# Two-layer network: sparse attention, gated convolution and mixture-of-experts for prompt and decode

A Trainium2 kernel in raw Bass, and a series of changes to it. Each change is traced through the code, then its result is given.

The kernel runs 256 prompt tokens and 32 sample tokens through an attention layer and a convolution layer, each followed by 32 routed experts with a capacity of 64 rows and extra passes when an expert overflows. Each engine has its own instruction block, and semaphores with counted values order every producer and consumer. One large SBUF tensor, `mem`, is carved into regions that several phases reuse, so `YT` shares the bytes of `XT`, `YA` those of `RELU`, and some of the sample's key and value pages lie over `BM`, `PB` and `COMB`. The tensor engine works into eight PSUM banks, which the scalar and vector engines evacuate. In the expert phase the GpSimd engine gathers rows by index, and the vector engine adds the gated expert rows to the scaled `X` before normalising it.

## The inputs

The reference program's inputs, by name, type and shape:

~~~text
x_prompt: float32 [1, 256, 1024]
x_sample: float32 [8, 4, 1024]
cache_k_a: float32 [1, 20, 128, 8, 64]
cache_v_a: float32 [1, 20, 128, 8, 64]
cache_k_b: float32 [1, 20, 128, 2, 64]
cache_v_b: float32 [1, 20, 128, 2, 64]
cache_k_idx: float32 [1, 20, 128, 64]
state_conv: float32 [1, 8, 2, 1024]
page_table: int32 [8, 2]
rel_bias: float32 [32, 16]
w_attn_in: float32 [1, 1024, 2888]
w_attn_out: float32 [1, 1024, 1024]
w_conv_in: float32 [1, 1024, 3072]
conv_w: float32 [1, 3, 1024]
w_conv_out: float32 [1, 1024, 1024]
w_router_group: float32 [2, 1024, 4]
b_router_group: float32 [2, 4]
w_router_expert: float32 [2, 1024, 32]
b_router_expert: float32 [2, 32]
w_exp_gate: float32 [2, 32, 1024, 512]
w_exp_up: float32 [2, 32, 1024, 512]
w_exp_down: float32 [2, 32, 512, 1024]
ln_g: float32 [2, 2, 1024]
ln_b: float32 [2, 2, 1024]
~~~

## The kernel

This version passes the check below. Parts that the changes do not touch are left out, as marked.

~~~python
import math
from contextlib import ExitStack
import numpy as np
import concourse.bass as bass
from concourse import mybir
F32 = mybir.dt.float32
I32 = mybir.dt.int32
U32 = mybir.dt.uint32
ALU = mybir.AluOpType
ACT = mybir.ActivationFunctionType
AX = mybir.AxisListType
D = 1024
DC = D // 128
SEQ = 256
DEC_B, DEC_T = 8, 4
NS = DEC_B * DEC_T
NTOK = SEQ + NS
TILES = [(0, 128), (128, 128), (256, NS)]
STEPS = (0, 2, 1)
DEPTH = 2
ALPHA = (2 * DEPTH) ** 0.25
EPS = 1e-5
PAST, PAGE = 256, 128
N_PAGES = PAST // PAGE
NK_S = PAST + DEC_T
HD, HA, HB, KVB, HI = 64, 8, 8, 2, 8
HEADS = HA + HB
TOPK_P = 64
TOPK_S = 65
ROUNDS_P = TOPK_P // 8
ROUNDS_S = -(-TOPK_S // 8)
PADS_S = ROUNDS_S * 8 - TOPK_S
IDX_SCALE = 1.0 / math.sqrt(64 * HI)
QK_SCALE = 1.0 / math.sqrt(HD)
NEG, TAKEN = -1e30, -3e38
NE, NG, EPG, FE = 32, 4, 8, 512
FC = FE // 128
CAP = 64
PASSES = -(-NTOK // CAP)
SLOTS = PASSES * NE * CAP
DIST0 = PAST + DEC_T - 1
TABLE_W = 388
W_BLOCKS = [(2304, 512), (2816, 72), (0, 512), (512, 512), (1024, 512), (1536, 512), (2048, 256)]
QA, KA, QB, KB, QI, KI, KBS = 0, 4, 8, 12, 13, 17, 18
PROJ = ([(0, 128 * c, 128, QI + c, None, None) for c in range(4)]
# ... lines 46 to 51 left out
P_KI, P_IDX, P_VA, P_KB, P_END = 5, 8, 18, 24, 27
P_MOBA = 19
PROJ_END = [sum(1 for p in PROJ if p[0] <= k) for k in range(len(W_BLOCKS))]
C_ID, C_TRI, C_ONE, C_IOTA, C_STAY = 0, 128, 256, 384, 512
C_REP, C_PAT, C_HM, C_NEW, C_OH = 512, 768, 832, 840, 904
C_END = C_OH + TABLE_W
# ... lines 58 to 86 left out
def build_in(nc, t, ctx):
    def sem(name):
        return ctx.enter_context(nc.semaphore(name))
    TOTAL = 53200
    mem = ctx.enter_context(nc.sbuf_tensor("mem", [128, TOTAL], F32))
    def region(lo, hi):
        at = [lo]
        def take(*dims):
            n = int(np.prod(dims))
            a = mem[:, at[0]:at[0] + n]
            at[0] += n + n % 2
            assert at[0] <= hi, (lo, hi, at[0])
            names = "abcd"[:len(dims)]
            if len(dims) > 1:
                sizes = {x: d for x, d in zip(names[:-1], dims)}
                a = a.rearrange("p (" + " ".join(names) + ") -> p " + " ".join(names), **sizes)
            return a
        return take
    SLOT = 3 * DC * FE
    S0 = TOTAL - 3 * SLOT
    WORK = 9396
    common = region(0, WORK)
    CST = common(C_STAY)
    X = common(3, D)
    XT = common(DC, NTOK)
    LNP = common(2, D)
    WR = common(DEPTH, DC, NG + NE)
    RBI = common(DEPTH, NG + NE)
    SLOTI, SLOTM, SLOTQ, TOKI, IDXC, FLAG = common(6), common(6), common(6), common(3), common(1), common(2)
    TOKF, IDXG = common(3), common(2)
    ZERO = common(SLOTS // 128)
    NEGH, L8, GT, GATE, EF, RK, QQ, SLOTF = common(1), common(8), common(6), common(6), common(6), common(6), common(6), common(6)
    TOP8, GIX, EIX, GSUM, RR, DEN = common(8), common(8), common(8), common(3), common(3), common(3)
    HOT, HOTK, LG, PEN, RANKT = common(3, NE), common(6, NE), common(NG + NE), common(NG), common(2, NE)
    STATS, MV, VE, RSTD = common(12), common(3, 2), common(3), common(3)
    XT_BANKS, LG_BANKS, RK_BANKS = (5, 6), (0, 4, 2), (7, 1, 3)
    ID, TRI, ONE = CST[:, C_ID:C_ID + 128], CST[:, C_TRI:C_TRI + 128], CST[:, C_ONE:C_ONE + 128]
    IOTA, IOTA_PAIR = CST[:, C_IOTA:C_IOTA + NE], CST[:, C_IOTA:C_IOTA + 2 * CAP]
    slots = [mem[:, S0 + k * SLOT:S0 + (k + 1) * SLOT] for k in range(3)]
    WG = [s[:, 0:4096].rearrange("p (c f) -> p c f", c=DC) for s in slots]
    WU = [s[:, 4096:8192].rearrange("p (c f) -> p c f", c=DC) for s in slots]
    WD = [s[:, 8192:12288].rearrange("p (c n) -> p c n", c=FC) for s in slots]
    slot0 = region(S0, S0 + SLOT)
    WOUT, V, KTOK = slot0(DC, D), slot0(3, 648), slot0(3, 704)
    att = region(S0 + SLOT, TOTAL)
    WIN = [att(DC, 512) for _ in range(3)]
    att_rest = region(S0 + 2 * SLOT, TOTAL)
    QKVT, BM = att_rest(19, NTOK), att_rest(17, 256)
    PB, COMB = att_rest(5, 256), att_rest(4, 256)
    YT = XT
    sample = region(S0 + SLOT, S0 + SLOT + 3 * 4096)
    KRAW = [sample(N_PAGES, 704) for _ in range(2)]
    KTB = [sample(6, NK_S) for _ in range(2)]
    over_bm = region(S0 + 2 * SLOT + 19 * NTOK, TOTAL)
    VRAW = [sample(N_PAGES, 640) for _ in range(2)] + [over_bm(N_PAGES, 640) for _ in range(4)] + [a[:, :, 0:640] for a in KRAW]
    KRAW.append(over_bm(N_PAGES, 704))
    OM = region(S0 + SLOT + 2 * N_PAGES * 704, S0 + 2 * SLOT)(2, 2, 512)
    QAS, QBS, QIS, PT = sample(4, DEC_B, 32), sample(DEC_B, 32), sample(DEC_B, 32), sample(4, 3, 128)
    RIS = [sample(NK_S) for _ in range(2)]
    work = region(WORK, S0)
    PTB, SELM, ACC, RELU = work(2, 2, 128), work(2, 256), work(2, 256), work(4, 256)
    YA = RELU
    SBIAS, SMASK, PS4, SCS = work(2, NK_S), work(NK_S), work(4, NK_S), work(NK_S + PADS_S)
    AC = work(C_END - C_STAY)
    TAB, RB = work(TABLE_W), work(17)
    MX, SUM, RIN = work(32), work(32), work(32)
    SMX, SSUM, SRIN, MX8, WVT, WV, WM, PGT, PN = work(4), work(4), work(4), work(8), work(8), work(2), work(2, 32), work(16), work(4, 32)
    REP, PAT, HM, NEW, OH = (AC[:, a - C_STAY:b - C_STAY] for a, b in (
        (C_REP, C_PAT), (C_PAT, C_HM), (C_HM, C_NEW), (C_NEW, C_OH), (C_OH, C_END)))
    NYO = 4
    moe = region(WORK, S0)
    HID, HT, YO, OHP = moe(2, FE), moe(2, FC, CAP), moe(NYO, D // 2), moe(2, 3, 2 * CAP)
    XROW = moe(2, D)
    XG = XROW[:, 0, :]
    XT2 = XT.rearrange("p c n -> p (c n)")
    XGT = [a.rearrange("p (c n) -> p c n", c=DC) for a in (XT2[:, 0:DC * 2 * CAP], XT2[:, DC * 2 * CAP:2 * DC * 2 * CAP])]
    YG = region(WORK, S0)(4, D)
    WC = [slots[2 * (k // 3)][:, 4096 * (k % 3):4096 * (k % 3 + 1)].rearrange("p (c n) -> p c n", c=DC) for k in range(6)]
    WCO = region(S0 + SLOT, TOTAL)(DC, D)
    ULT = region(S0 + SLOT + 8192, TOTAL)(D)
    cv = region(WORK, S0)
    ZT, UB, HSB, CB = cv(DC, NTOK), cv(2, SEQ + 2 + DEC_B * 6), cv(2, NTOK), cv(2, NTOK)
    behind_yg = region(WORK + 4 * D, S0)
    SCW, SCT, UL = behind_yg(D), behind_yg(DC, 19), behind_yg(DC, 18)
    bank = [ctx.enter_context(nc.psum_tensor(f"bank{i}", [128, 512], F32)) for i in range(8)]
    SHIFTS = 16
    N_BIAS = 128 // SHIFTS + 9
    table_d = nc.dram_tensor("bias_table", [SHIFTS, 17, TABLE_W], F32).ap()
    xrows_d = [nc.dram_tensor(f"x_rows{i}", [NTOK, D], F32).ap() for i in range(DEPTH)]
    slot_tok_d = [nc.dram_tensor(f"slot_token{i}", [SLOTS, 1], I32).ap() for i in range(DEPTH)]
    yslot_d = [nc.dram_tensor(f"slot_out{i}", [NE * CAP, D], F32).ap() for i in range(DEPTH)]
    ymore_d = [nc.dram_tensor(f"slot_more{i}", [SLOTS - NE * CAP, D], F32).ap() for i in range(DEPTH)]
# ... lines 179 to 190 left out
    kt_psum, kt_evac, k_new, q_zero, q_cut, smp_S, smp_Sevac, smp_relu = (
        sem(n) for n in ("kt_psum", "kt_evac", "k_new", "q_zero", "q_cut", "smp_S", "smp_Sevac", "smp_relu"))
    w_psum, w_mat, sc_psum, sc_mask, rep_psum = (sem(n) for n in ("w_psum", "w_mat", "sc_psum", "sc_mask", "rep_psum"))
    smp_scored, smp_exp, smp_p, smp_T, smp_Tevac, smp_O, smp_cut, smp_yT, smp_y = (
        sem("smp_" + n) for n in ("scored", "exp", "p", "T", "Tevac", "O", "cut", "yT", "y"))
    op_psum, ln_stat, ln_rstd, ln_done = (sem(n) for n in ("op_psum", "ln_stat", "ln_rstd", "ln_done"))
    ro_psum, ro_top, ro_exp, ro_hot, ro_rank, ro_slot = (sem("ro_" + n) for n in ("psum", "top", "exp", "hot", "rank", "slot"))
    st_x, zero_set, st_zero = (sem(n) for n in ("st_x", "zero_set", "st_zero"))
    ld_wg = [sem(f"ld_wg{k}") for k in range(3)]
    ld_wu = [sem(f"ld_wu{k}") for k in range(3)]
    ld_wd = [sem(f"ld_wd{k}") for k in range(3)]
    oh_slot, oh_half, oh_ready, ix_psum, ix_ready, xg_T, xg_evac, gu_psum, silu_done, h_done, ht_T, ht_evac, dn_psum, y_evac = (
        sem(n) for n in ("oh_slot", "oh_half", "oh_ready", "ix_psum", "ix_ready", "xg_T", "xg_evac", "gu_psum", "silu_done", "h_done", "ht_T", "ht_evac", "dn_psum", "y_evac"))
    xr_ld = [sem(f"xr_ld{k}") for k in range(2)]
    st_y = [sem(f"st_y{k}") for k in range(NYO)]
    ygath = [sem(f"ygath{k}") for k in range(4)]
    x_alpha, y_used, pe_passed, pool_passed = sem("x_alpha"), sem("y_used"), sem("pe_passed"), sem("pool_passed")
    ld_wc = [sem(f"ld_wc{k}") for k in range(2)]
    cv_in_T, cv_in, cv_psum, cv_h, cv_u, cv_z, cv_lT, cv_lsb = (
        sem("cv_" + n) for n in ("in_T", "in", "psum", "h", "u", "z", "lT", "lsb"))
    more = [{n: sem(f"more{i}_{n}") for n in ("scat", "w", "tok", "gath", "T", "Tevac", "gu", "silu", "h", "hT", "hTe", "dn", "y", "st", "more")} for i in range(DEPTH)]
    def linker(eng, own):
        n = [0]
        def link(ins):
            n[0] += 1
            ins.then_inc(own, 1)
            eng.wait_ge(own, n[0])
        return link
    def wait(eng, s, value):
        if isinstance(value, int) and value <= 0:
            return
        eng.wait_ge(s, value)
    def number(i, u):
        return 6 * i + u
    ORDER = [(2, 1, 0), (0, 2, 1)]
    def slot_of(layer, u):
        return ORDER[layer][u % 3]
    def slot_loads(layer, i, u):
        before = sum(1 for e in range(layer * NE) if slot_of(0, e) == slot_of(layer, u))
        return 16 * (before + 2 * i + u // 3 + 1)
    def store_count(layer, e):
        return 32 * (layer * (NE // NYO) + e // NYO + 1)
    NOWHERE = 4096
    NPAIR = NE // 2
    def row_loads(layer, q):
        return 16 * (layer * (NPAIR // 2) + q // 2 + 1)
    def ygath_count(layer, j):
        return 16 * (layer * (2 if j % 4 < 2 else 1) + j // 4 + 1)
    AHEAD, NP, NSB = 2, 5, 2
    S_BANKS = (0, 1)
    def proj_bank(g):
        return 4 + g % 4 if g < P_MOBA else 6 + g % 2
    pages = "l p t h d -> (l p) t (h d)"
    k_caches = [(t["cache_k_a"].rearrange(pages), 0, 512), (t["cache_k_b"].rearrange(pages), 512, 128),
                (t["cache_k_idx"].rearrange("l p t d -> (l p) t d"), 640, 64)]
    v_caches = [(t["cache_v_a"].rearrange(pages), 0, 512), (t["cache_v_b"].rearrange(pages), 512, 128)]
    n_phys = k_caches[0][0].shape[0]
    def load_batch(eng, b, caches, buf, done):
        for pg in range(N_PAGES):
            page = eng.value_load(PGT[0:1, b * N_PAGES + pg:b * N_PAGES + pg + 1].bitcast(I32), min_val=0, max_val=n_phys - 1)
            for cache, lo, n in caches:
                eng.dma_start(buf[:, pg, lo:lo + n], cache[page]).then_inc(done, 16)
    tiled = "(t p) n -> p t n"
    flat = "l b t h d -> (l b t) (h d)"
# ... lines 255 to 257 left out
    def _(sp):
# ... lines 259 to 288 left out
        for b in range(2, DEC_B):
            wait(sp, kt_psum, 3 * (b - 2))
            if b == 2:
                sp.wait_ge(att_Oevac, HEADS // 2)
            load_batch(sp, b, k_caches, KRAW[b % 3], ld_k[b % 3])
        for b in range(6, DEC_B):
# ... lines 295 to 313 left out
        def experts(layer):
            base = NE * layer
            load_expert(layer, 2)
            sp.wait_ge(ln_done, 6 * layer + 3)
            load_ln(2 * layer + 1)
            load_gate_up(layer, 3)
            for e in range(3, NE):
                if e + 1 < NE:
                    load_gate_up(layer, e + 1)
                load_down(layer, e)
            s = more[layer]
            full = sp.value_load(FLAG[0:1, layer:layer + 1].bitcast(I32), min_val=0, max_val=1)
            with sp.If(full > 0):
                sp.wait_ge(dn_psum, base + NE)
                with sp.Fori(1, PASSES) as r:
                    with sp.Fori(0, NE) as e:
                        sp.wait_ge(s["dn"], (r - 1) * NE + e)
                        sp.dma_start(WG[0], t["w_exp_gate"][layer, e].rearrange("(p c) f -> p c f", c=DC)).then_inc(s["w"], 16)
                        sp.dma_start(WU[0], t["w_exp_up"][layer, e].rearrange("(p c) f -> p c f", c=DC)).then_inc(s["w"], 16)
                        sp.dma_start(WD[0], t["w_exp_down"][layer, e].rearrange("(c p) n -> p c n", p=128)).then_inc(s["w"], 16)
                sp.wait_ge(s["dn"], n_more)
                sp.wait_ge(s["st"], 32 * n_more)
            with sp.Else():
                sp.nop()
# ... lines 338 to 343 left out
        w_cv = t["w_conv_in"][0].rearrange("(c p) n -> p c n", p=128)
        def load_conv(half, parts=range(3)):
            for part in parts:
                lo = part * D + half * 512
                sp.dma_start(WC[3 * half + part], w_cv[:, :, lo:lo + 512]).then_inc(ld_wc[half], 16)
        sp.wait_ge(gu_psum, NE - 2)
        sp.wait_ge(dn_psum, NE - 2)
        load_conv(0, (0, 1))
        for k in range(4):
            sp.wait_ge(ygath[k], ygath_count(0, k + 4 if k < 2 else k))
        load_conv(0, (2,))
        load_conv(1)
# ... lines 356 to 375 left out
    def _(pool):
# ... lines 377 to 389 left out
        def skew(offset, dims):
            return bass.AP(tensor=table_d.tensor, offset=offset, ap=dims)
# ... lines 392 to 394 left out
        for a in range(128 // SHIFTS):
            rows = slice(SHIFTS * a, SHIFTS * (a + 1))
            pool.dma_start(BM[rows], skew(DIST0 - 128 - SHIFTS * a, [[pitch - 1, SHIFTS], [TABLE_W, 17], [1, 256]])).then_inc(ld_bias, 16)
        for q in range(4):
            for g in range(2):
# ... lines 400 to 403 left out
        for u in range(2 * HB):
# ... lines 405 to 408 left out
            pool.wait_ge(sel_ready, qt + 1)
            wait(pool, att_scored, 2 * HA + u - 3)
            nc.gpsimd.tensor_tensor(COMB[:, u % 4, 0:n], BM[:, h, 256 - n:256] if qt == 0 else BM[:, h, 0:n],
                                    SELM[:, qt, 0:n], ALU.add).then_inc(comb_ready, 1)
        for b in range(DEC_B):
# ... lines 414 to 418 left out
            if b == 1:
                pool.wait_ge(ld_pt, 16)
                pool.wait_ge(att_Oevac, HEADS // 2)
                for v in range(2, 6):
                    load_batch(pool, v, v_caches, VRAW[v], ld_v_pool)
# ... lines 424 to 428 left out
        def experts(layer):
# ... lines 430 to 433 left out
            pool.wait_ge(zero_set, 5 + layer)
            pool.wait_ge(st_x, 48 * (layer + 1))
            for q in range(NPAIR):
                Q = NPAIR * layer + q
# ... lines 438 to 470 left out
            for j in range(6):
                i = STEPS[j // 2]
                n, col = TILES[i][1], 2 * i + j % 2
                if j >= 4:
                    pool.wait_ge(y_used, 6 * layer + j - 3)
                with pool.If(full > 0):
                    pool.indirect_dma_start(
# ... lines 478 to 483 left out
                pool.indirect_dma_start(
                    out=YG[0:n, j % 4, :], out_offset=None, in_=yslot_d[layer],
                    in_offset=bass.IndirectOffsetOnAxis(ap=SLOTI[0:n, col:col + 1].bitcast(I32), axis=0),
                    bounds_check=NE * CAP - 1, oob_is_err=False).then_inc(ygath[j % 4], 16)
            rstd(2 * layer + 1)
        rstd(0)
# ... lines 490 to 493 left out
    def _(act):
        def copy(out, in_):
            return nc.scalar.copy(out, in_)
        def silu(out, in_):
            return nc.scalar.activation(out, in_, ACT.Silu)
# ... lines 499 to 501 left out
        def evac_xT(k, steps=range(3)):
            for j in steps:
                lo, n = TILES[STEPS[j]]
                for half in range(2):
                    act.wait_ge(xT_psum, 6 * k + 2 * j + half + 1)
                    copy(XT[:, 4 * half:4 * half + 4, lo:lo + n],
                         bank[XT_BANKS[half]][:, :].rearrange("p (c n) -> p c n", c=4)[:, :, 0:n]).then_inc(xT_evac, 1)
        def route(layer):
            for j, i in enumerate(STEPS):
                lo, rows = TILES[i]
                act.wait_ge(ln_done, 6 * layer + j + 1)
                act.dma_start(xrows_d[layer][lo:lo + rows], X[0:rows, i, :]).then_inc(st_x, 16)
                evac_xT(2 * layer + 1, [j])
                m, n = 3 * layer + j, TILES[i][1]
                act.wait_ge(ro_top, 2 * m + 1)
                nc.scalar.activation(L8[0:n, 0:NG], L8[0:n, 0:NG], ACT.Exp, bias=GT[0:n, 0:1],
                                     accum_out=GSUM[0:n, i:i + 1]).then_inc(ro_exp, 1)
                act.wait_ge(ro_top, 2 * m + 2)
                nc.scalar.activation(RR[0:n, i:i + 1], TOP8[0:n, 1:2], ACT.Exp, bias=GT[0:n, 1:2]).then_inc(ro_exp, 1)
        act.wait_ge(tab_psum, 1)
        copy(TAB[0:17, :], bank[7][0:17, 0:TABLE_W]).then_inc(tab_sb, 1)
        act.wait_ge(tab_sb, 1)
        for lo, n in ((0, 16), (16, 1)):
# ... lines 525 to 527 left out
        def evac_proj(g):
            _, _, n, chunk, tile, col = PROJ[g]
            act.wait_ge(proj_psum, g + 1)
            src = bank[proj_bank(g)]
            if (tile, n) == (2, 512):
                for r in range(4):
                    last = copy(V[0:NS, 2, n // 4 * r:n // 4 * (r + 1)], src[NS * r:NS * r + NS, 0:n // 4])
                last.then_inc(proj_evac, 1)
            elif chunk is None:
                rows = TILES[tile][1]
                copy(V[0:rows, tile, col:col + n], src[0:rows, 0:n]).then_inc(proj_evac, 1)
            elif chunk == KB:
                copy(QKVT[:, KB, :], src[:, 0:NTOK])
                copy(QKVT[0:64, KBS, :], src[64:128, 0:NTOK])
                copy(QKVT[64:128, KBS, :], src[0:64, 0:NTOK]).then_inc(proj_evac, 1)
            elif chunk == KI:
                copy(QKVT[0:64, KI, :], src[0:64, 0:NTOK])
                copy(QKVT[64:128, KI, :], src[0:64, 0:NTOK]).then_inc(proj_evac, 1)
            else:
                copy(QKVT[:, chunk, :], src[:, 0:NTOK]).then_inc(proj_evac, 1)
        def relu_idx(i):
            n = 128 * (i // HI + 1)
            act.wait_ge(idx_psum, i + 1)
            wait(act, idx_acc, i - 3)
            nc.scalar.activation(RELU[:, i % 4, 0:n], bank[i % 4][:, 0:n], ACT.Relu).then_inc(idx_relu, 1)
        def exps(u):
            n = 128 * (u % 2 + 1)
            act.wait_ge(att_scored, u + 1)
            nc.scalar.activation(PB[:, u % NP, 0:n], PB[:, u % NP, 0:n], ACT.Exp, bias=MX[:, u:u + 1], scale=-1.0,
                                 accum_out=SUM[:, u:u + 1]).then_inc(att_exp, 1)
        def evac_T(u):
            act.wait_ge(att_T, u + 1)
            wait(act, att_O, u - 1)
            copy(PTB[:, u % 2, 0:u % 2 + 1, :], bank[2 + u % 2][:, 0:128 * (u % 2 + 1)].rearrange("p (a b) -> p a b", b=128)).then_inc(att_Tevac, 1)
        def unit(u):
            evac_T(u)
            if u + AHEAD < 2 * HEADS:
                exps(u + AHEAD)
            if u % 4 == 3:
                act.wait_ge(att_O, u + 1)
                y = YA[:, u // 4, :] if u < 2 * HA else YT[:, u // 4, 0:SEQ]
                copy(y, bank[4 + (u // 4) % 2][:, 0:SEQ]).then_inc(att_Oevac, 1)
        for g in range(P_MOBA):
            evac_proj(g)
            if P_IDX <= g < P_IDX + HI:
                relu_idx(2 * (g - P_IDX))
                relu_idx(2 * (g - P_IDX) + 1)
        act.wait_ge(idx_acc, 2 * HI)
        for u in range(AHEAD):
            exps(u)
        for k in range(P_END - P_MOBA):
            evac_proj(P_MOBA + k)
            unit(2 * k)
            unit(2 * k + 1)
        for u in range(2 * HA, 2 * HEADS):
            unit(u)
        for b in range(DEC_B):
            wait(act, smp_S, b - 1)
            for j in range(3):
                g = 3 * b + j
                act.wait_ge(kt_psum, g + 1)
                src = bank[g % 4][:, :].rearrange("p (a b) -> p a b", b=128)
                if j < 2:
                    copy(KTB[b % 2][:, 0:4, 128 * j:128 * j + 128], src).then_inc(kt_evac, 1)
                else:
                    copy(KTB[b % 2][:, 4, 0:PAST], src[:, 0:2, :])
                    copy(KTB[b % 2][0:64, 5, 0:PAST], src[0:64, 2:4, :]).then_inc(kt_evac, 1)
            if b % 4 == 3:
                act.wait_ge(smp_S, b + 1)
                nc.scalar.activation(RIS[b // 4], bank[6][:, 0:NK_S], ACT.Relu).then_inc(smp_relu, 1)
        for js in ((0, 1), (2, 3)):
# ... lines 599 to 602 left out
            for j in js:
                act.wait_ge(smp_T, j + 1)
                copy(PT[:, j, :, :], bank[2 + j % 2][:, 0:384].rearrange("p (a b) -> p a b", b=128)).then_inc(smp_Tevac, 1)
        for mixer in range(2):
            act.wait_ge(smp_yT, mixer + 1)
            copy(YT[:, 4 * mixer:4 * mixer + 4, SEQ:NTOK],
                 bank[4 + mixer][:, 0:4 * NS].rearrange("p (c n) -> p c n", c=4)).then_inc(smp_y, 1)
        def experts(layer):
            base = NE * layer
            def store(row0, table, y, done):
                for h in range(2):
                    act.dma_start(table[bass.ds(row0, CAP), 512 * h:512 * h + 512], y[CAP * h:CAP * h + CAP]).then_inc(done, 16)
            def gathered(i, v):
                Q = base // 2 + 3 * i + v
                v = (3 * i + v) % 2
                act.wait_ge(xg_T, Q + 1)
                wait(act, gu_psum, 2 * Q - 2)
                for half in range(2):
                    last = copy(XGT[v][:, 4 * half:4 * half + 4, :],
                                bank[half][:, 0:8 * CAP].rearrange("p (c n) -> p c n", c=4))
                last.then_inc(xg_evac, 1)
            def output(i, u):
                e = number(i, u)
                E, k, b = base + e, u % 2, e % NYO
                act.wait_ge(dn_psum, E + 1)
                wait(act, st_y[b], store_count(layer, e) - 32)
                copy(YO[0:2 * CAP, b, :], bank[6 + k][0:2 * CAP, :]).then_inc(y_evac, 1)
                act.wait_ge(y_evac, E + 1)
                store(e * CAP, yslot_d[layer], YO[0:2 * CAP, b, :], st_y[b])
            def step(i, u, before, nxt):
                E, k = base + number(i, u), u % 2
                act.wait_ge(gu_psum, E + 1)
                wait(act, ht_T, E - 1)
                silu(HID[CAP:2 * CAP, k, :], bank[2 + k][0:CAP, :]).then_inc(silu_done, 1)
                if nxt is not None:
                    gathered(*nxt)
                if before is not None:
                    output(*before)
            gathered(0, 0)
            act.wait_ge(st_x, 48 * (layer + 1))
            for i, (_, n) in enumerate(TILES):
                nc.scalar.activation(X[0:n, i, :], X[0:n, i, :], ACT.Copy, scale=ALPHA).then_inc(x_alpha, 1)
            for e in range(NE):
                q = e // 2 + 1
                step(e // 6, e % 6, ((e - 1) // 6, (e - 1) % 6) if e else None, (q // 3, q % 3) if e % 2 and q < NPAIR else None)
            output(NE // 6, NE % 6 - 1)
            s = more[layer]
            full = act.value_load(FLAG[0:1, layer:layer + 1].bitcast(I32), min_val=0, max_val=1)
            for k in range(NYO):
                act.wait_ge(st_y[k], 32 * (NE // NYO) * (layer + 1))
            with act.If(full > 0):
                with act.Fori(1, PASSES) as r:
                    with act.Fori(0, NE) as e:
                        n = (r - 1) * NE + e
                        act.wait_ge(s["T"], n + 1)
                        copy(XGT[0][:, :, 0:CAP], bank[0][:, 0:DC * CAP].rearrange("p (c n) -> p c n", c=DC)).then_inc(s["Tevac"], 1)
                        act.wait_ge(s["gu"], n + 1)
                        silu(HID[CAP:2 * CAP, 0, :], bank[2][0:CAP, :]).then_inc(s["silu"], 1)
                        act.wait_ge(s["dn"], n + 1)
                        act.wait_ge(s["st"], 32 * n)
                        copy(YO[0:2 * CAP, 0, :], bank[6][0:2 * CAP, :]).then_inc(s["y"], 1)
                        act.wait_ge(s["y"], n + 1)
                        store(n * CAP, ymore_d[layer], YO[0:2 * CAP, 0, :], s["st"])
                act.wait_ge(s["st"], 32 * n_more)
            with act.Else():
                act.nop()
        route(0)
        experts(0)
        act.dma_start(SCW[0:16, :], t["state_conv"].rearrange("l b w d -> (l b w) d")).then_inc(ld_state, 16)
        act.dma_start(SCW[16:19, :], t["conv_w"][0]).then_inc(ld_state, 16)
        act.wait_ge(cv_in_T, 1)
        copy(SCT, bank[7][:, 0:DC * 19].rearrange("p (c n) -> p c n", c=DC)).then_inc(cv_in, 1)
        evac_xT(2)
        for j in range(DC):
            k = j % 2
            act.wait_ge(cv_psum, 3 * j + 1)
            wait(act, cv_u, j - 1)
            copy(HSB[:, k, :], bank[3 * k][:, 0:NTOK]).then_inc(cv_h, 1)
        act.wait_ge(cv_lT, 1)
        copy(ULT[0:18, 0:512], bank[6][0:18, :])
        copy(ULT[0:18, 512:D], bank[7][0:18, :]).then_inc(cv_lsb, 1)
        route(1)
        experts(1)
    @block.vector
    def _(dve):
        link = linker(dve, dve_own)
        V_ = nc.vector
# ... lines 690 to 698 left out
        for i in range(2 * HI):
# ... lines 700 to 703 left out
            if h == 0:
                V_.tensor_scalar(acc, RELU[:, i % 4, 0:n], w, None, ALU.mult).then_inc(idx_acc, 1)
            else:
                V_.scalar_tensor_tensor(acc, RELU[:, i % 4, 0:n], w, acc, ALU.mult, ALU.add).then_inc(idx_acc, 1)
            dve.wait_ge(idx_acc, i + 1)
        dve.wait_ge(ld_bias, 16 * N_BIAS)
        def select_top(scores, rounds, rows):
            for _ in range(rounds):
                link(V_.max(MX8[0:rows, :], scores))
# ... lines 713 to 722 left out
        def score(u):
# ... lines 724 to 729 left out
            else:
                dve.wait_ge(comb_ready, u - 2 * HA + 1)
                bias = COMB[:, u % 4, 0:n]
            V_.tensor_tensor_reduce(PB[:, u % NP, 0:n], bank[S_BANKS[u % NSB]][:, 0:n], bias, -QK_SCALE, 3e38,
# ... lines 734 to 788 left out
        for g in range(2):
            dve.wait_ge(smp_O, g + 1)
            V_.tensor_tensor(OM[:, 0, g, :].rearrange("p (h d) -> p h d", h=HA),
                             bank[4 + g][:, :].rearrange("p (h d) -> p h d", h=HA), mask, ALU.mult).then_inc(smp_cut, 1)
        dve.wait_ge(smp_Sevac, 2)
        for g in range(2):
# ... lines 795 to 808 left out
        def norm_rows(k, j):
            i = STEPS[j]
            n = TILES[i][1]
            x = X[0:n, i, :]
            V_.bn_stats(STATS[0:n, 0:6], X[0:n, i, 0:512])
            link(V_.bn_stats(STATS[0:n, 6:12], X[0:n, i, 512:D]))
            link(V_.bn_aggr(MV[0:n, i, :], STATS[0:n, :]))
            V_.tensor_scalar(VE[0:n, i:i + 1], MV[0:n, i, 1:2], EPS, None, ALU.add).then_inc(ln_stat, 1)
            dve.wait_ge(ld_ln, 32 * (k + 1))
            link(V_.scalar_tensor_tensor(x, x, MV[0:n, i, 0:1], LNP[0:n, 0, :], ALU.subtract, ALU.mult))
            dve.wait_ge(ln_rstd, 3 * k + j + 1)
            V_.scalar_tensor_tensor(x, x, RSTD[0:n, i:i + 1], LNP[0:n, 1, :], ALU.mult, ALU.add).then_inc(ln_done, 1)
# ... lines 821 to 863 left out
        def choose_rows(layer, i, v):
            q = 3 * i + v
            Q = NE // 2 * layer + q
# ... lines 867 to 880 left out
        def find_rows(layer, q):
            Q = NPAIR * layer + q
# ... lines 883 to 886 left out
        def route(layer):
            for buf, value in ((L8, NEG), (RK, 0.0), (EF, 0.0)):
                last = V_.memset(buf, value)
            link(last)
            dve.wait_ge(ld_small, 8 * 16)
            mixed(layer, 0)
            mixed(layer, 1)
            choose(layer, 0)
            choose(layer, 1)
            rank(layer, 0)
            mixed(layer, 2)
            choose(layer, 2)
            rank(layer, 1)
            rank(layer, 2)
            link(V_.scalar_tensor_tensor(SLOTF, EF, float(CAP), RK, ALU.mult, ALU.add))
            link(V_.tensor_scalar(QQ, RK, float(CAP), float(SLOTS), ALU.is_ge, ALU.mult))
            V_.tensor_tensor(SLOTQ, SLOTF, QQ, ALU.add).then_inc(oh_slot, 1)
            choose_rows(layer, 0, 0)
            choose_rows(layer, 0, 1)
            for q in range(2):
                find_rows(layer, q)
            link(V_.memset(QQ, 0.0))
            for r in range(1, PASSES):
                link(V_.scalar_tensor_tensor(QQ, RK, float(r * CAP), QQ, ALU.is_ge, ALU.add))
            link(V_.scalar_tensor_tensor(SLOTF, QQ, float(NE * CAP - CAP), SLOTF, ALU.mult, ALU.add))
            V_.tensor_copy(SLOTI.bitcast(I32), SLOTF).then_inc(ro_slot, 1)
            link(V_.tensor_scalar(QQ, RK, float(CAP), -float(SLOTS + NE * CAP), ALU.is_lt, ALU.mult))
            link(V_.tensor_scalar(QQ, QQ, -1.0, -float(NE * CAP), ALU.mult, ALU.add))
            link(V_.tensor_tensor(SLOTF, SLOTF, QQ, ALU.add))
            V_.tensor_copy(SLOTM.bitcast(I32), SLOTF)
            link(V_.tensor_reduce(GT[0:1, 3:4], bank[RK_BANKS[2]][0:1, NE:2 * NE], AX.X, ALU.max))
            link(V_.tensor_scalar(GT[0:1, 4:5], GT[0:1, 3:4], float(CAP), None, ALU.is_gt))
            V_.tensor_copy(FLAG[0:1, layer:layer + 1].bitcast(I32), GT[0:1, 4:5]).then_inc(ro_slot, 1)
            dve.wait_ge(ro_exp, 6 * (layer + 1))
            for i, (_, n) in enumerate(TILES):
                link(V_.tensor_scalar(DEN[0:n, i:i + 1], RR[0:n, i:i + 1], 1.0, GSUM[0:n, i:i + 1], ALU.add, ALU.mult))
                link(V_.reciprocal(GATE[0:n, 2 * i:2 * i + 1], DEN[0:n, i:i + 1]))
                link(V_.tensor_tensor(GATE[0:n, 2 * i + 1:2 * i + 2], GATE[0:n, 2 * i:2 * i + 1], RR[0:n, i:i + 1], ALU.mult))
        def experts(layer):
            base = NE * layer
            def hidden(i, u, q):
                E, k = base + number(i, u), u % 2
                dve.wait_ge(silu_done, E + 1)
                h = HID[CAP:2 * CAP, k, :]
                V_.tensor_tensor(h, h, bank[2 + k][CAP:2 * CAP, :], ALU.mult).then_inc(h_done, 1)
                if q is not None:
                    find_rows(layer, q)
                dve.wait_ge(ht_T, E + 1)
                wait(dve, dn_psum, E - 1)
                V_.tensor_copy(HT[:, k, :, :], bank[4 + k][:, 0:FC * CAP].rearrange("p (f n) -> p f n", f=FC)).then_inc(ht_evac, 1)
            for e in range(NE):
                q = e // 2 + 2 if e % 2 == 0 and e // 2 + 2 < NPAIR else None
                if q is not None:
                    choose_rows(layer, q // 3, q % 3)
                hidden(e // 6, e % 6, q)
            s = more[layer]
            full = dve.value_load(FLAG[0:1, layer:layer + 1].bitcast(I32), min_val=0, max_val=1)
            with dve.If(full > 0):
                with dve.Fori(1, PASSES) as r:
                    with dve.Fori(0, NE) as e:
                        n = (r - 1) * NE + e
                        dve.wait_ge(s["silu"], n + 1)
                        V_.tensor_tensor(HID[CAP:2 * CAP, 0, :], HID[CAP:2 * CAP, 0, :], bank[2][CAP:2 * CAP, :], ALU.mult).then_inc(s["h"], 1)
                        dve.wait_ge(s["hT"], n + 1)
                        V_.tensor_copy(HT[:, 0, :, :], bank[4][:, 0:FC * CAP].rearrange("p (f n) -> p f n", f=FC)).then_inc(s["hTe"], 1)
                dve.wait_ge(s["st"], 32 * n_more)
            with dve.Else():
                dve.nop()
            for j, i in enumerate(STEPS):
                n = TILES[i][1]
                x = X[0:n, i, :]
                dve.wait_ge(x_alpha, 3 * (layer + 1))
                for k in range(2):
                    dve.wait_ge(ygath[2 * j % 4 + k], ygath_count(layer, 2 * j + k))
                    V_.scalar_tensor_tensor(x, YG[0:n, 2 * j % 4 + k, :], GATE[0:n, 2 * i + k:2 * i + k + 1], x,
                                            ALU.mult, ALU.add).then_inc(y_used, 1)
                    dve.wait_ge(y_used, 6 * layer + 2 * j + k + 1)
                norm_rows(2 * layer + 1, j)
        route(0)
        experts(0)
        for k in range(2):
            link(V_.memset(UB[:, k, 0:2], 0.0))
        dve.wait_ge(cv_in, 1)
        for j in range(DC):
            k = j % 2
            up, us = UB[:, k, 0:SEQ + 2], UB[:, k, SEQ + 2:].rearrange("p (b w) -> p b w", b=DEC_B)
            cp, cs = CB[:, k, 0:SEQ], CB[:, k, SEQ:NTOK].rearrange("p (b q) -> p b q", b=DEC_B)
            gate_c = bank[3 * k + 2]
            V_.tensor_copy(us[:, :, 0:2], SCT[:, j, 0:16].rearrange("p (b w) -> p b w", b=DEC_B))
            dve.wait_ge(cv_h, j + 1)
            dve.wait_ge(cv_psum, 3 * j + 3)
            V_.tensor_tensor(up[:, 2:], HSB[:, k, 0:SEQ], gate_c[:, 0:SEQ], ALU.mult)
            V_.tensor_tensor(us[:, :, 2:6], HSB[:, k, SEQ:NTOK].rearrange("p (b q) -> p b q", b=DEC_B),
                             gate_c[:, SEQ:NTOK].rearrange("p (b q) -> p b q", b=DEC_B), ALU.mult).then_inc(cv_u, 1)
            dve.wait_ge(cv_u, j + 1)
            w = [SCT[:, j, 16 + i:17 + i] for i in range(3)]
# ... lines 983 to 993 left out
    def _(pe):
        mm = nc.tensor.matmul
        def tr(out, in_, n):
            return nc.tensor.transpose(out, in_, ID[0:n, 0:n] if n is not None else ID[CAP:2 * CAP, CAP:2 * CAP])
        pe.wait_ge(ld_const, 32)
        pe.wait_ge(ld_rb, 16)
        mm(bank[7][0:17, 0:TABLE_W], RB[0:33, :], OH[0:33, :], start=True, stop=True).then_inc(tab_psum, 1)
        def transpose_x(k, steps=range(3)):
            for j in steps:
# ... lines 1003 to 1014 left out
        def project_in(g):
            load, lo, n, chunk, tile, _ = PROJ[g]
            if g == 0 or PROJ[g - 1][0] != load:
                pe.wait_ge(ld_win[load % 3], 16 * (load // 3 + 1))
            wait(pe, proj_evac, g - 3 if g < P_MOBA else g - 1)
            w = WIN[load % 3][:, :, lo:lo + n]
            out = bank[proj_bank(g)]
# ... lines 1022 to 1066 left out
        def values(u):
            h, qt = u // 2, u % 2
            pe.wait_ge(att_Tevac, u + 1)
            if u % 4 == 0:
                wait(pe, att_Oevac, u // 4 - 1)
            col = 64 * h if h < HA else 512 + 64 * ((h - HA) // (HB // KVB))
            out = bank[4 + (h // 2) % 2][64 * (h % 2):64 * (h % 2) + 64, 128 * qt:128 * qt + 128]
# ... lines 1074 to 1086 left out
        for g in range(P_MOBA):
# ... lines 1088 to 1090 left out
            if P_IDX <= g < P_IDX + HI:
                index_scores(2 * (g - P_IDX))
                index_scores(2 * (g - P_IDX) + 1)
        pe.wait_ge(idx_relu, 2 * HI)
        pe.wait_ge(proj_evac, P_VA - 2)
        for u in range(AHEAD):
# ... lines 1097 to 1104 left out
        for u in range(2 * HA, 2 * HEADS):
            unit(u)
            if u % 2 == 1 and (u - 2 * HA) // 2 < 6:
                keys_to_tokens((u - 2 * HA) // 2)
        values(2 * HEADS - 1)
        def project_small(feat, w):
            lo = TILES[2][0]
            for c in range(DC):
                for r in range(4):
                    last = mm(bank[4][NS * r:NS * r + NS, 0:D // 4], feat[:, c, lo:lo + NS],
                              w[:, c, D // 4 * r:D // 4 * (r + 1)], start=c == 0, stop=c == DC - 1)
            last.then_inc(op_psum, 1)
        def project(i, half, feat, w, chunks=range(DC)):
            lo, n = TILES[i]
            for c in chunks:
                rows = YA[:, c, lo:lo + n] if feat is YT and c < 4 and lo < SEQ else feat[:, c, lo:lo + n]
                last = mm(bank[2 * i + half][0:n, :], rows, w[:, c, 512 * half:512 * half + 512],
                          start=c == 0, stop=c == DC - 1)
            if half == 1 and chunks[-1] == DC - 1:
                last.then_inc(op_psum, 1)
        pe.wait_ge(att_Oevac, HEADS // 2)
        for g in range(2):
            last = mm(bank[7][:, 8 * g:8 * g + 8], REP[0:NS, 128 * g:128 * g + 128], V[0:NS, 2, 640:648], start=True, stop=True)
        last.then_inc(w_psum, 1)
        pe.wait_ge(q_cut, 1)
        def transpose_keys(b):
            pe.wait_ge(ld_k[b % 3], 16 * 3 * N_PAGES * (b // 3 + 1))
            for j in range(3):
                g = 3 * b + j
# ... lines 1134 to 1143 left out
        for b in range(DEC_B):
# ... lines 1145 to 1154 left out
            mm(bank[5][rows, 0:NK_S], QBS[:, b, :], KTB[b % 2][:, 4, :], start=True, stop=True)
            mm(bank[6][rows, 0:NK_S], QIS[0:64, b, :], KTB[b % 2][0:64, 5, :], start=True, stop=True).then_inc(smp_S, 1)
        pe.wait_ge(smp_relu, 2)
        pe.wait_ge(w_mat, 2)
# ... lines 1159 to 1184 left out
        for g in range(2):
            pe.wait_ge(ld_v, 16 * 2 * N_PAGES * 2 * (g + 1))
            pe.wait_ge(ld_v_pool, 16 * 2 * N_PAGES * 4)
            values_sample(0, g, 0, 512)
            if g == 0:
# ... lines 1190 to 1192 left out
        for g in range(2):
            mm(bank[6 + g][:, 0:NK_S], REP[0:NS, 128 * g:128 * g + 128], SMASK[0:NS, :], start=True, stop=True).then_inc(rep_psum, 1)
        to_tokens(0)
        project(0, 1, YT, WOUT, range(0, 4))
# ... lines 1197 to 1211 left out
        def ranks(layer, j):
# ... lines 1213 to 1222 left out
            last.then_inc(ro_rank, 1)
        def mix_and_route(layer, feat, w):
            if layer == 1:
                project(0, 0, feat, w)
# ... lines 1227 to 1239 left out
        def experts(layer):
# ... lines 1241 to 1260 left out
            def find_rows(q):
                Q = NPAIR * layer + q
# ... lines 1263 to 1266 left out
            def gathered(q):
                Q = NPAIR * layer + q
                pe.wait_ge(xr_ld[q % 2], row_loads(layer, q))
                wait(pe, xg_evac, Q)
                pe.wait_ge(ix_ready, min(Q + 2, NPAIR * (layer + 1)))
                for c in range(DC):
                    last = tr(bank[c // 4][:, 2 * CAP * (c % 4):2 * CAP * (c % 4 + 1)], chunk(XROW[:, q % 2, :], c), 2 * CAP)
                last.then_inc(xg_T, 1)
            def output(i, u):
                E, k, s = base + number(i, u), u % 2, slot_of(layer, u)
                pe.wait_ge(ht_evac, E + 1)
                wait(pe, y_evac, E - 1)
                pe.wait_ge(ld_wd[s], slot_loads(layer, i, u))
                down(HT[:, k, :, :], WD[s], bank[6 + k]).then_inc(dn_psum, 1)
            def step(i, u, before):
                e = number(i, u)
                E, k, s, v = base + number(i, u), u % 2, slot_of(layer, u), e // 2 % 2
                pe.wait_ge(xg_evac, base // 2 + e // 2 + 1)
                wait(pe, h_done, E - 1)
                pe.wait_ge(ld_wg[s], slot_loads(layer, i, u))
                gate_up(XGT[v][:, :, CAP * k:CAP * k + CAP], WG[s], WU[s], bank[2 + k],
                        (ld_wu[s], slot_loads(layer, i, u))).then_inc(gu_psum, 1)
                if e % 2 == 0 and e // 2 + 2 < NPAIR:
                    find_rows(e // 2 + 2)
                if e % 2 == 1 and e // 2 + 1 < NPAIR:
                    gathered(e // 2 + 1)
                if before is not None:
                    output(*before)
                pe.wait_ge(h_done, E + 1)
                wait(pe, ht_evac, E - 1)
                pe.sem_inc(pe_passed, 1)
                transpose_h(HID[CAP:2 * CAP, k, :], bank[4 + k]).then_inc(ht_T, 1)
# ... lines 1299 to 1343 left out
        for j in range(DC):
            half = j // 4
            if j % 4 == 0:
                pe.wait_ge(ld_wc[half], 48)
            wait(pe, cv_z, j - 1)
            for part in range(3):
# ... lines 1350 to 1362 left out
_INS = ["x_prompt", "x_sample", "cache_k_a", "cache_v_a", "cache_k_b", "cache_v_b", "cache_k_idx", "state_conv", "page_table",
        "rel_bias", "w_attn_in", "w_attn_out", "w_conv_in", "conv_w", "w_conv_out", "w_router_group", "b_router_group",
        "w_router_expert", "b_router_expert", "w_exp_gate", "w_exp_up", "w_exp_down", "ln_g", "ln_b"]
_OUTS = [("y_prompt", (1, SEQ, D)), ("y_sample", (DEC_B, DEC_T, D)),
# ... lines 1367 to 1372 left out
def kernel(**inputs):
# ... lines 1374 to 1380 left out
    for name, a in arrays.items():
        t[name] = nc.dram_tensor(name, a.shape, mybir.dt.from_np(a.dtype), kind="ExternalInput").ap()
    for name, shape in _OUTS:
        t[name] = nc.dram_tensor(name, shape, F32, kind="ExternalOutput").ap()
# ... lines 1385 to 1388 left out
~~~

## The check

Each version is built for the chip and then run in the instruction-level simulator with its race detector on. The run must end, and the outputs must be finite and agree with the reference within bounds. A version can fail by a data race (a PSUM bank conflict among them), a semaphore race, a deadlock, NaN or inf, wrong values, a read of memory that it has not written, or a refusal by the build. The simulator fills memory that was never written with NaN and refuses most reads of bytes that still belong to an earlier tile.

## Change 1, to the kernel above

~~~diff
--- before.py
+++ after.py
@@ -1117,8 +1117,7 @@
         def project(i, half, feat, w, chunks=range(DC)):
             lo, n = TILES[i]
             for c in chunks:
-                rows = YA[:, c, lo:lo + n] if feat is YT and c < 4 and lo < SEQ else feat[:, c, lo:lo + n]
-                last = mm(bank[2 * i + half][0:n, :], rows, w[:, c, 512 * half:512 * half + 512],
+                last = mm(bank[2 * i + half][0:n, :], feat[:, c, lo:lo + n], w[:, c, 512 * half:512 * half + 512],
                           start=c == 0, stop=c == DC - 1)
             if half == 1 and chunks[-1] == DC - 1:
                 last.then_inc(op_psum, 1)
~~~

The change makes `project` read every chunk's stationary operand from `feat`, dropping the branch that took chunks 0 to 3 of the prompt tiles from `YA`. Two things are to be checked: whether `YT[:, 0:4, 0:SEQ]` holds the first eight heads' attention output when `project` reads it, and whether the sample tile's rows and the calls with another `feat` keep the operands they had.

The scalar engine's `unit` stores finished heads with `y = YA[:, u // 4, :] if u < 2 * HA else YT[:, u // 4, 0:SEQ]`. With `HA` at 8, units 3, 7, 11 and 15 go to `YA`, chunks 0 to 3, and units 19, 23, 27 and 31 go to `YT`, chunks 4 to 7. `YA = RELU` and `YT = XT` are different buffers. `YT[:, 0:4, 0:SEQ]` is therefore part of `XT`, which the copies in `evac_xT` fill with transposed token rows. The call `project(0, 1, YT, WOUT, range(0, 4))` now multiplies those token rows by the `WOUT` rows meant for the first eight heads.

The sample tile is projected by `project_small`, which reads `feat[:, c, lo:lo + NS]` and is not touched by the diff. Its rows come from `YT[:, 4 * mixer:4 * mixer + 4, SEQ:NTOK]`, as the copies before `smp_y` write them. A call with another `feat` failed `feat is YT`, so its operand is also unchanged.

No wait moves, so the run ends. The prompt rows lose half of their attention output, and every later prompt value built on them is wrong.

Verdict: it gives wrong values.

Result: the version gave wrong values.

~~~text
output 0 (1, 256, 1024): relative error 2.732e-01 (under 2e-2 is asked for); farthest at (0, 134, 758): -1.2433488368988037 for 0.08667930960655212
output 1 (8, 4, 1024): relative error 3.717e-07 (under 2e-2 is asked for); farthest at (6, 2, 705): 2.209357738494873 for 2.209359645843506
output 2 (1, 1, 256, 8, 64): relative error 3.204e-07 (under 2e-2 is asked for); farthest at (0, 0, 78, 6, 23): 1.3761677742004395 for 1.3761658668518066
output 3 (1, 1, 256, 8, 64): relative error 3.179e-07 (under 2e-2 is asked for); farthest at (0, 0, 112, 4, 24): -0.23154078423976898 for -0.23153966665267944
output 4 (1, 1, 256, 2, 64): relative error 3.199e-07 (under 2e-2 is asked for); farthest at (0, 0, 134, 0, 22): -3.3746886253356934 for -3.3746869564056396
[cut]
~~~

## Change 2, to the kernel above

~~~diff
--- before.py
+++ after.py
@@ -639,9 +639,6 @@
                 if before is not None:
                     output(*before)
             gathered(0, 0)
-            act.wait_ge(st_x, 48 * (layer + 1))
-            for i, (_, n) in enumerate(TILES):
-                nc.scalar.activation(X[0:n, i, :], X[0:n, i, :], ACT.Copy, scale=ALPHA).then_inc(x_alpha, 1)
             for e in range(NE):
                 q = e // 2 + 1
                 step(e // 6, e % 6, ((e - 1) // 6, (e - 1) % 6) if e else None, (q // 3, q % 3) if e % 2 and q < NPAIR else None)
~~~

The change deletes from the scalar engine's `experts` the wait on `st_x` and the three activations that scale `X` by `ALPHA` and increment `x_alpha`. Two things are to be checked: whether `dve.wait_ge(x_alpha, 3 * (layer + 1))` can be satisfied in each layer, and whether `X` carries the factor `ALPHA` when the gated rows of `YG` are added to it.

Each deleted activation ended in `.then_inc(x_alpha, 1)`, one for each of the three entries of `TILES`, so three in a layer. That is exactly what `dve.wait_ge(x_alpha, 3 * (layer + 1))` asks for. In layer 0 the wait needs 3 and the count stays 0, so the vector engine parks at j = 0, ahead of its first sum.

The two sums of each step are what raise `y_used`. GpSimd issues gathers 0 to 3, then at j = 4 meets `pool.wait_ge(y_used, 6 * layer + j - 3)`, which needs 1 and finds 0. `ygath[0]` therefore stays at 16, while the sync engine waits for `ygath_count(0, 4)`, which is 32, before it loads the last part of the first convolution weights. The tensor engine needs `ld_wc[0]` at 48 and only two loads, 32, are issued. The `norm_rows` behind these sums is never reached, so `ln_done` stops too. None of these parked engines can raise `x_alpha`.

The diff also leaves `X` without the factor `ALPHA`, but the wait stands before the sum, so no such value is formed.

Verdict: it deadlocks.

Result: the version deadlocked.

~~~text
DeadlockException: Deadlock detected!
simulate(): machine quiescent with 13 timeline(s) still parked — deadlock:
  The program has branches, so an instruction said to be still to come may never run.
  Core 0: DVE is stuck at I-4275 (EventSemaphore, just before kernel.py:958): x_alpha (Sem212) is 0 and must be >= 3. Nothing found on this core adds to it.
  Core 0: PL is stuck at I-1556 (CompareAndBranch, just before kernel.py:477): y_used (Sem213) is 0 and must be >= 1. DVE I-4276 (TensorScalarPtr, kernel.py:958) would add 1, but comes 1 instruction after I-4275, where DVE is stuck; 11 more instructions would add to it.
  Core 0: PE is stuck at I-7782 (EventSemaphore, just before kern
~~~

## Change 3, to the kernel above

~~~diff
--- before.py
+++ after.py
@@ -572,7 +572,6 @@
             if P_IDX <= g < P_IDX + HI:
                 relu_idx(2 * (g - P_IDX))
                 relu_idx(2 * (g - P_IDX) + 1)
-        act.wait_ge(idx_acc, 2 * HI)
         for u in range(AHEAD):
             exps(u)
         for k in range(P_END - P_MOBA):
~~~

The change removes the scalar engine's wait for `idx_acc` to reach `2 * HI` before its first `exps`. Two things are to be checked: whether the vector engine's last read of `RELU` is ordered before `unit` copies into `YA`, which shares its bytes, and whether `exps` still waits for the `PB` and `MX` values that it reads.

The vector engine's index loop makes `2 * HI` = 16 trips. Each reads `RELU[:, i % 4, 0:n]` in an instruction that raises `idx_acc`, and closes with `dve.wait_ge(idx_acc, i + 1)`. The loop is left only when `idx_acc` is 16 and the last read of `RELU` has finished. `score` is defined below that loop, so everything it issues stands behind it in the vector engine's program. On the scalar engine `relu_idx` itself waits only up to `idx_acc` 12, but `exps(0)` opens with `act.wait_ge(att_scored, u + 1)`, and `att_scored` counts scores. Passing it means that the sixteen reads are over. The first copy into `YA` is in `unit(3)`, which the scalar engine reaches after `exps(0)`, so the shared bytes are free.

`exps(u)` reads `PB[:, u % NP, 0:n]` and `MX[:, u:u + 1]`. The slot of `PB` is written by the `tensor_tensor_reduce` in `score(u)`, and the wait for `att_scored` at u + 1 stands inside `exps`, where the diff leaves it. `idx_acc` counted accumulations from `RELU` alone and ordered nothing in `PB` or `MX`.

Verdict: it passes the check.

Result: the version passed the check.

## Change 4, on top of change 3

~~~diff
--- before.py
+++ after.py
@@ -145,7 +145,6 @@
     RIS = [sample(NK_S) for _ in range(2)]
     work = region(WORK, S0)
     PTB, SELM, ACC, RELU = work(2, 2, 128), work(2, 256), work(2, 256), work(4, 256)
-    YA = RELU
     SBIAS, SMASK, PS4, SCS = work(2, NK_S), work(NK_S), work(4, NK_S), work(NK_S + PADS_S)
     AC = work(C_END - C_STAY)
     TAB, RB = work(TABLE_W), work(17)
@@ -204,7 +203,7 @@
     xr_ld = [sem(f"xr_ld{k}") for k in range(2)]
     st_y = [sem(f"st_y{k}") for k in range(NYO)]
     ygath = [sem(f"ygath{k}") for k in range(4)]
-    x_alpha, y_used, pe_passed, pool_passed = sem("x_alpha"), sem("y_used"), sem("pe_passed"), sem("pool_passed")
+    y_gated, y_used, pe_passed, pool_passed = sem("y_gated"), sem("y_used"), sem("pe_passed"), sem("pool_passed")
     ld_wc = [sem(f"ld_wc{k}") for k in range(2)]
     cv_in_T, cv_in, cv_psum, cv_h, cv_u, cv_z, cv_lT, cv_lsb = (
         sem("cv_" + n) for n in ("in_T", "in", "psum", "h", "u", "z", "lT", "lsb"))
@@ -565,8 +564,7 @@
                 exps(u + AHEAD)
             if u % 4 == 3:
                 act.wait_ge(att_O, u + 1)
-                y = YA[:, u // 4, :] if u < 2 * HA else YT[:, u // 4, 0:SEQ]
-                copy(y, bank[4 + (u // 4) % 2][:, 0:SEQ]).then_inc(att_Oevac, 1)
+                copy(YT[:, u // 4, 0:SEQ], bank[4 + (u // 4) % 2][:, 0:SEQ]).then_inc(att_Oevac, 1)
         for g in range(P_MOBA):
             evac_proj(g)
             if P_IDX <= g < P_IDX + HI:
@@ -638,9 +636,6 @@
                 if before is not None:
                     output(*before)
             gathered(0, 0)
-            act.wait_ge(st_x, 48 * (layer + 1))
-            for i, (_, n) in enumerate(TILES):
-                nc.scalar.activation(X[0:n, i, :], X[0:n, i, :], ACT.Copy, scale=ALPHA).then_inc(x_alpha, 1)
             for e in range(NE):
                 q = e // 2 + 1
                 step(e // 6, e % 6, ((e - 1) // 6, (e - 1) % 6) if e else None, (q // 3, q % 3) if e % 2 and q < NPAIR else None)
@@ -665,6 +660,11 @@
                 act.wait_ge(s["st"], 32 * n_more)
             with act.Else():
                 act.nop()
+            for j, i in enumerate(STEPS):
+                n = TILES[i][1]
+                y0 = YG[0:n, 2 * j % 4, :]
+                act.wait_ge(ygath[2 * j % 4], ygath_count(layer, 2 * j))
+                nc.scalar.activation(y0, y0, ACT.Copy, scale=GATE[0:n, 2 * i:2 * i + 1]).then_inc(y_gated, 1)
         route(0)
         experts(0)
         act.dma_start(SCW[0:16, :], t["state_conv"].rearrange("l b w d -> (l b w) d")).then_inc(ld_state, 16)
@@ -953,13 +953,14 @@
                 dve.nop()
             for j, i in enumerate(STEPS):
                 n = TILES[i][1]
-                x = X[0:n, i, :]
-                dve.wait_ge(x_alpha, 3 * (layer + 1))
-                for k in range(2):
-                    dve.wait_ge(ygath[2 * j % 4 + k], ygath_count(layer, 2 * j + k))
-                    V_.scalar_tensor_tensor(x, YG[0:n, 2 * j % 4 + k, :], GATE[0:n, 2 * i + k:2 * i + k + 1], x,
-                                            ALU.mult, ALU.add).then_inc(y_used, 1)
-                    dve.wait_ge(y_used, 6 * layer + 2 * j + k + 1)
+                x, y0, y1 = X[0:n, i, :], YG[0:n, 2 * j % 4, :], YG[0:n, 2 * j % 4 + 1, :]
+                done = 6 * layer + 2 * j
+                dve.wait_ge(y_gated, 3 * layer + j + 1)
+                dve.wait_ge(ygath[2 * j % 4 + 1], ygath_count(layer, 2 * j + 1))
+                V_.scalar_tensor_tensor(y1, y1, GATE[0:n, 2 * i + 1:2 * i + 2], y0, ALU.mult, ALU.add).then_inc(y_used, 1)
+                dve.wait_ge(y_used, done + 1)
+                V_.scalar_tensor_tensor(x, x, ALPHA, y1, ALU.mult, ALU.add).then_inc(y_used, 1)
+                dve.wait_ge(y_used, done + 2)
                 norm_rows(2 * layer + 1, j)
         route(0)
         experts(0)
@@ -1116,8 +1117,7 @@
         def project(i, half, feat, w, chunks=range(DC)):
             lo, n = TILES[i]
             for c in chunks:
-                rows = YA[:, c, lo:lo + n] if feat is YT and c < 4 and lo < SEQ else feat[:, c, lo:lo + n]
-                last = mm(bank[2 * i + half][0:n, :], rows, w[:, c, 512 * half:512 * half + 512],
+                last = mm(bank[2 * i + half][0:n, :], feat[:, c, lo:lo + n], w[:, c, 512 * half:512 * half + 512],
                           start=c == 0, stop=c == DC - 1)
             if half == 1 and chunks[-1] == DC - 1:
                 last.then_inc(op_psum, 1)
~~~

The change drops `YA` so that all prompt attention output goes to `YT`, and replaces the early `ALPHA` scaling of `X` with a scalar-engine gating of `YG` and a rewritten sum. Two things are to be checked: whether each gather into a reused `YG` row follows, through `y_used`, that row's last read, and whether `project_in` has finished reading `XT` before `unit` writes `YT`.

Gather j fills row `j % 4` of `YG`, and gathers 4 and 5 wait for `y_used` at 1 and 2 past `6 * layer`. At step 0 the first new sum reads `y0`, row 0, and gives increment 1. The second reads `y1`, row 1, and gives increment 2. The scalar engine's gating of row 0 precedes both through `y_gated`. Each gather follows its row's last read.

`YT = XT`, and `unit(3)` now copies into `YT[:, 0, 0:SEQ]`. The scalar engine runs `evac_proj(P_MOBA + k)`, then units 2k and 2k + 1, so `unit(3)` falls at k = 1 and `unit(7)` at k = 3. `project_in` waits for `proj_evac` at g - 1. Groups 23 to 26, `KB` and the three value tiles of the last weight block, thus need groups 21 to 24 evacuated, at k = 2 to 5, behind `unit(3)` on a queue that the Trainium skill's PSUM page calls strict FIFO. By then chunk 0 of `XT` holds attention output in the prompt's columns. Groups 25 and 26 need groups 23 and 24, at k = 4 and 5, behind `unit(7)`, with chunk 1 replaced as well. The prompt's second set of keys and values is wrong; columns from `SEQ` on stay intact.

Verdict: it gives wrong values.

Result: the version gave wrong values.

~~~text
output 0 (1, 256, 1024): relative error 2.588e-02 (under 2e-2 is asked for); farthest at (0, 2, 335): -0.06291169673204422 for 0.20917613804340363
output 1 (8, 4, 1024): relative error 3.736e-07 (under 2e-2 is asked for); farthest at (2, 3, 818): -2.7015371322631836 for -2.701535224914551
output 2 (1, 1, 256, 8, 64): relative error 4.299e-07 (under 2e-2 is asked for); farthest at (0, 0, 69, 4, 47): 2.6918036937713623 for 2.691800117492676
output 3 (1, 1, 256, 8, 64): relative error 4.281e-07 (under 2e-2 is asked for); farthest at (0, 0, 5, 1, 26): 2.1934001445770264 for 2.1933984756469727
output 4 (1, 1, 256, 2, 64): relative error 3.558e-01 (under 2e-2 is asked for); farthest at (0, 0, 250, 0, 12): -0.009200111031532288 for 1.6774301528930664
[cut]
~~~

## Change 5, to the kernel above

~~~diff
--- before.py
+++ after.py
@@ -138,8 +138,8 @@
     KRAW = [sample(N_PAGES, 704) for _ in range(2)]
     KTB = [sample(6, NK_S) for _ in range(2)]
     over_bm = region(S0 + 2 * SLOT + 19 * NTOK, TOTAL)
-    VRAW = [sample(N_PAGES, 640) for _ in range(2)] + [over_bm(N_PAGES, 640) for _ in range(4)] + [a[:, :, 0:640] for a in KRAW]
     KRAW.append(over_bm(N_PAGES, 704))
+    VRAW = [sample(N_PAGES, 640) for _ in range(2)] + [over_bm(N_PAGES, 640) for _ in range(4)] + [a[:, :, 0:640] for a in KRAW[0:2]]
     OM = region(S0 + SLOT + 2 * N_PAGES * 704, S0 + 2 * SLOT)(2, 2, 512)
     QAS, QBS, QIS, PT = sample(4, DEC_B, 32), sample(DEC_B, 32), sample(DEC_B, 32), sample(4, 3, 128)
     RIS = [sample(NK_S) for _ in range(2)]
@@ -238,6 +238,11 @@
         return 16 * (layer * (2 if j % 4 < 2 else 1) + j // 4 + 1)
     AHEAD, NP, NSB = 2, 5, 2
     S_BANKS = (0, 1)
+    def t_bank(u):
+        return 2 + u % 2 if u < 2 * HA else 2
+    def o_bank(u):
+        return 4 + (u // 4) % 2 if u < 2 * HA else 3
+    KEY_BANK = 7
     def proj_bank(g):
         return 4 + g % 4 if g < P_MOBA else 6 + g % 2
     pages = "l p t h d -> (l p) t (h d)"
~~~

The change allocates `KRAW[2]` ahead of the four `VRAW` buffers in `over_bm`, slices `KRAW[0:2]` for the last `VRAW` entries, and defines `t_bank`, `o_bank` and `KEY_BANK`. Two things are to be checked: whether `VRAW` keeps one correctly placed buffer per batch, and whether loads into the moved buffers start only after the last reads of `BM`, `PB` and `COMB` beneath them.

`KRAW` holds two `sample` buffers when `KRAW.append(over_bm(N_PAGES, 704))` adds a third. The slice `KRAW[0:2]` then gives `VRAW` 2 + 4 + 2 = 8 buffers, one for each of `DEC_B` batches, with entries 6 and 7 over `KRAW[0]` and `KRAW[1]`. The `sample` takes keep their order, so those addresses stay. In `over_bm`, `KRAW[2]` takes 1408 words at offset 0 and the four value buffers 5120 from 1408, 6528 in all, inside the 6656 of `BM`, `PB` and `COMB`. The new bank helpers gain no caller in the diff.

The sync engine loads `KRAW[2]` first at b = 2, after `sp.wait_ge(att_Oevac, HEADS // 2)`. GpSimd loads `VRAW[2]` to `VRAW[5]` after the same count, 8. `unit` raises `att_Oevac` at u = 3, 7 and so on to 31, so 8 follows unit 31. By then `exps(31)` has seen `att_scored` at 32, `evac_T(31)` has seen `att_T` at 32, and the scores from `COMB` have seen `comb_ready` at 16. All reads of the bias, the masks and `PB` are finished, wherever in the region a buffer lies.

Verdict: it passes the check.

Result: the version passed the check.
